# A change to a kernel

A Trainium2 kernel in Tile. Each change is traced through the code before it is run; then its result is given, and at the end why.

## The inputs

From the reference program:

~~~python
D_MODEL = 2048
BATCH = 1
SEQ = 256
DEPTH = 1
CHUNK = 64
D_MIX = D_MODEL
D_CONV = D_MIX // 2
D_SSM = D_MIX - D_CONV
CONV_WIDTH = 31
SSM_GROUP = 16
SSM_GROUPS = D_SSM // SSM_GROUP
SSM_STATE = 64
N_MEM = 256
MEM_HEADS = 4
MEM_HEAD_DIM = D_MODEL // MEM_HEADS
PEER_HEADS = 8
PEER_KEYS = 128
PEER_EXPERTS = PEER_KEYS * PEER_KEYS
PEER_DKEY = 128
PEER_HALF = PEER_DKEY // 2
PEER_TOPK = 16
PEER_BLOCK = 128
EPS = 1e-6
kernel_name = "hybrid_conv_s5_peer_memxattn"
F32 = jnp.float32
~~~

The reference program's inputs, by name, type and shape:

~~~text
x: float32 [1, 256, 2048]
mem: float32 [1, 256, 2048]
norm_mix_g: float32 [1, 2048]
w_in: float32 [1, 2048, 3072]
conv_w: float32 [1, 31, 1024]
conv_b: float32 [1, 1024]
conv_ln_g: float32 [1, 1024]
conv_ln_b: float32 [1, 1024]
ssm_lam_re: float32 [1, 64, 64]
ssm_lam_im: float32 [1, 64, 64]
ssm_log_dt: float32 [1, 64]
ssm_b_re: float32 [1, 64, 64, 16]
ssm_b_im: float32 [1, 64, 64, 16]
ssm_c_re: float32 [1, 64, 16, 64]
ssm_c_im: float32 [1, 64, 16, 64]
ssm_d: float32 [1, 1024]
ssm_glu_w: float32 [1, 1024, 1024]
grp_norm_conv_g: float32 [1, 1024]
grp_norm_ssm_g: float32 [1, 1024]
w_out: float32 [1, 2048, 2048]
norm_mem_g: float32 [1, 2048]
mem_norm_g: float32 [1, 2048]
w_q_mem: float32 [1, 2048, 2048]
w_kv_mem: float32 [1, 2048, 4096]
w_o_mem: float32 [1, 2048, 2048]
norm_ffn_g: float32 [1, 2048]
peer_w_q: float32 [1, 2048, 1024]
peer_keys: float32 [1, 8, 2, 128, 64]
peer_u: float32 [1, 16384, 2048]
peer_v: float32 [1, 16384, 2048]
final_norm_g: float32 [2048]
~~~

## The kernel

This version passes the check below. Parts that the changes do not touch are left out, as marked.

~~~python
import math
from contextlib import ExitStack
import concourse.bass as bass
import concourse.tile as tile
from concourse import mybir
from concourse.masks import make_identity
from concourse._compat import with_exitstack
F32 = mybir.dt.float32
F32R = mybir.dt.float32r
BF16 = mybir.dt.bfloat16
I32 = mybir.dt.int32
U32 = mybir.dt.uint32
AF = mybir.ActivationFunctionType
ALU = mybir.AluOpType
AX = mybir.AxisListType
PSUM = bass.MemoryType.PSUM
DRAM = bass.MemoryType.DRAM
P = 128
T = 256
NTT = T // P
D = 2048
KT = D // P
CH = 1024
CQ = CH // P
CW = 31
PAD = CW - 1
KG = 2
AHEAD = 500
S5_AHEAD = 700
NPAIR = 32
NS = 64
NH = 4
HD = D // NH
PH = 8
TOPK = 16
NSLOT = PH * TOPK
NB = 128
EPS = 1e-6
MAGIC = 12582912.0
TWO_PI_HI = 6.28125
TWO_PI_LO = 2.0 * math.pi - 6.28125
NEG = -3.0e38
GATHER_BUFS = 5
KD = 6
DU = KD * P
DG = D - DU
GROUPS = ((1, 1, 2, 2, 2), (2, 2, 2, 2))
GC = 576
GU = 64
DC = D - GC
COLS = [slice(c, min(c + 512, DC)) for c in range(0, DC, 512)]
NCH = len(COLS)
VG_BUFS = 6
VR_BUFS = 4
LRB = 4
NWHOLE = 1
POOL_M = 0
W_IN, W_K, W_V = True, True, True
TAIL_AT = 110
ROUTE_RATE = 2.9
DENSE_RATE = 1.0
BUILD_RATE = 2.9
R_X = "APAV"
R_BY = ("PAAA", "PAVPAPVA")
@with_exitstack
def trunk(ctx, tc, a, out, dbg=None):
    nc = tc.nc
    V, S, G, PE, SY = nc.vector, nc.scalar, nc.gpsimd, nc.tensor, nc.sync
    def bc(ap, shape):
        return ap.to_broadcast(shape)
    consts = ctx.enter_context(tc.tile_pool(name="consts", bufs=1))
    small = ctx.enter_context(tc.tile_pool(name="small", bufs=4))
    dram = ctx.enter_context(tc.tile_pool(name="dram", bufs=1, space=DRAM))
    ident = consts.tile([P, P], F32, name="ident")
    make_identity(nc, ident)
    ones = consts.tile([P, P], F32, name="ones")
    V.memset(ones, 1.0 / CH)
    eps_t = consts.tile([P, 1], F32, name="eps_t")
    V.memset(eps_t, EPS)
    iota = consts.tile([P, T], F32, name="iota")
    G.iota(iota.bitcast(I32), pattern=[[1, T]], base=0, channel_multiplier=0)
    V.tensor_copy(iota, iota.bitcast(I32))
    identb = consts.tile([P, P], BF16, name="identb")
    V.tensor_copy(identb, ident)
    negp = consts.tile([P, 1], F32, name="negp")
    G.iota(negp.bitcast(I32), pattern=[[0, 1]], base=0, channel_multiplier=-1)
    V.tensor_copy(negp, negp.bitcast(I32))
    h_dram = dram.tile([T, D], F32, name="h_dram")
    def split(hi, lo, src):
        S.copy(hi, src)
        V.tensor_sub(lo, src, hi.bitcast(F32))
    def row_bcast(vec):
        return bass.AP(tensor=vec.tensor, offset=vec.offset, ap=[[0, P], [1, D]])
    def rstd_of(dst, ssq, n):
        S.activation(dst, ssq, AF.Sqrt, bias=eps_t[: dst.shape[0]], scale=1.0 / n)
        V.reciprocal(dst, dst)
    def row_rstd(ssq, name):
        r = consts.tile([P, NTT], F32, name=name)
        V.tensor_reduce(r, ssq, axis=AX.X, op=ALU.add)
        rstd_of(r, r, D)
        return r
    wbx = ctx.enter_context(ExitStack())
    uctx = ctx.enter_context(ExitStack())
    with ExitStack() as wctx:
        atx = wctx.enter_context(ExitStack())
        wp = wctx.enter_context(tc.tile_pool(name="wp", bufs=3, side="right"))
        at = atx.enter_context(tc.tile_pool(name="at", bufs=1))
        psm = wctx.enter_context(tc.tile_pool(name="psm", bufs=3, space=PSUM))
        pst = wctx.enter_context(tc.tile_pool(name="pst", bufs=2, space=PSUM))
        def act_tiles(pool=None):
            pool = pool or at
            hi = [pool.tile([P, 4, T], F32R, name=f"aT_hi{j}") for j in range(KT // 4)]
            lo = [pool.tile([P, 4, T], F32R, name=f"aT_lo{j}") for j in range(KT // 4)]
            return hi, lo
        def whole_matmuls(ps, x, raw, j, begin, end, rows_out):
            for i in range(KG):
                k = (j - (KT // KG - NWHOLE)) * KG + i
                first, last = begin and i == 0, end and i == KG - 1
                if rows_out:
                    for tt in range(NTT):
                        PE.matmul(ps[tt], x[:, k, tt * P:(tt + 1) * P], raw[:, i, :], start=first, stop=last)
                else:
                    for cb in range(4):
                        PE.matmul(ps[cb // 2][:, cb % 2, :], raw[:, i, cb * P:(cb + 1) * P], x[:, k, :],
                                  start=first and cb % 2 == 0, stop=last and cb % 2 == 1, skip_group_check=True)
        def linear(x, w, c0, ncol, evac, rows_out, kt=KT, korder=None, pool_lo=False, ahead=AHEAD, whole=None):
            xh, xl = x
            js = korder or range(kt // KG)
            for n, c in enumerate(range(c0, c0 + ncol, 512)):
                ps = [psm.tile([P, 512] if rows_out else [P, 2, T], F32, name="mm", tag="mm") for _ in range(2)]
                for m, j in enumerate(js):
                    with tc.high_priority(offset=ahead):
                        raw = wp.tile([P, KG, 512], F32, name="w_raw", bufs=5)
                        SY.dma_start(raw, w[j * KG * P:(j + 1) * KG * P, c:c + 512].rearrange("(k p) c -> p k c", p=P))
                        full = whole is not None and j >= kt // KG - NWHOLE
                        if full:
                            whole_matmuls(ps, whole, raw, j, m == 0, m == len(js) - 1, rows_out)
                            continue
                        hi = wp.tile([P, KG, 512], F32R, name="w_hi")
                        lo = wp.tile([P, KG, 512], F32R, name="w_lo")
                        S.copy(hi, raw)
                        if pool_lo and m % 2 == POOL_M:
                            G.tensor_sub(raw, raw, hi.bitcast(F32))
                            S.copy(lo, raw)
                        else:
                            V.tensor_sub(lo, raw, hi.bitcast(F32))
                    for i in range(KG):
                        k = j * KG + i
                        first, last = m == 0 and i == 0, m == len(js) - 1 and i == KG - 1
                        ah, al = xh[k // 4][:, k % 4, :], xl[k // 4][:, k % 4, :]
                        if rows_out:
                            for tt in range(NTT):
                                o = ps[tt]
                                ts = slice(tt * P, (tt + 1) * P)
                                PE.matmul(o, ah[:, ts], hi[:, i, :], start=first, stop=False)
                                PE.matmul(o, ah[:, ts], lo[:, i, :], start=False, stop=False)
                                PE.matmul(o, al[:, ts], hi[:, i, :], start=False, stop=last)
                        else:
                            for cb in range(4):
                                o = ps[cb // 2][:, cb % 2, :]
                                wh = hi[:, i, cb * P:(cb + 1) * P]
                                wl = lo[:, i, cb * P:(cb + 1) * P]
                                PE.matmul(o, wh, ah, start=first and cb % 2 == 0, stop=False, skip_group_check=True)
                                PE.matmul(o, wh, al, start=False, stop=False, skip_group_check=True)
                                PE.matmul(o, wl, ah, start=False, stop=last and cb % 2 == 1, skip_group_check=True)
                for half in range(2):
                    evac(n, half, ps[half])
                yield n
        def run(g):
            for _ in g:
                pass
        h1_dram = dram.tile([P, NTT, D], F32, name="h1_dram")
        k_dram = dram.tile([P, KT, T], F32, name="k_dram")
        v_dram = dram.tile([P, NTT, D], F32, name="v_dram")
        with ExitStack() as mctx:
            rows = mctx.enter_context(tc.tile_pool(name="rows", bufs=1))
            mp = mctx.enter_context(tc.tile_pool(name="mp", bufs=1))
            s5w = mctx.enter_context(tc.tile_pool(name="s5w", bufs=2))
            psb = mctx.enter_context(tc.tile_pool(name="psb", bufs=1, space=PSUM))
            def load_norm(src, gain, name):
                ssq = consts.tile([P, NTT, 4], F32, name=f"ssq_{name}")
                x = act_tiles()
                xw = mp.tile([P, NWHOLE * KG, T], F32, name="x_whole")
                for n in range(4):
                    cs_ = slice(512 * n, 512 * n + 512)
                    xc = rows.tile([P, NTT, 512], F32, name="xc", bufs=2)
                    SY.dma_start(xc, src[:, cs_].rearrange("(t p) d -> p t d", p=P))
                    gb = rows.tile([P, 512], F32, name="gb", bufs=2)
                    SY.dma_start(gb, row_bcast(gain)[:, cs_])
                    for tt in range(NTT):
                        junk = rows.tile([P, 512], F32, name="sqj")
                        S.activation(junk, xc[:, tt, :], AF.Square, accum_out=ssq[:, tt, n:n + 1])
                    V.tensor_mul(xc, xc, bc(gb[:, None, :], [P, NTT, 512]))
                    for tt in range(NTT):
                        pt = pst.tile([P, 4, P], F32, name="pt", tag="pt")
                        for i in range(4):
                            PE.transpose(pt[:, i, :], xc[:, tt, i * P:(i + 1) * P], ident)
                        ts = slice(tt * P, (tt + 1) * P)
                        split(x[0][n][:, :, ts], x[1][n][:, :, ts], pt)
                        k0 = max(KT - NWHOLE * KG - 4 * n, 0)
# ... lines 201 to 203 left out
                r8 = small.tile([P, NTT], F32, name="r8")
                V.tensor_scalar(r8, r, float(CH), None, op0=ALU.mult)
                dg = mp.tile([P, NTT, P], F32, name="dg", bufs=1)
                pr = pst.tile([P, T], F32, name="pr", tag="pt")
                for tt in range(NTT):
                    V.tensor_scalar(dg[:, tt, :], ident, r8[:, tt:tt + 1], None, op0=ALU.mult)
                    PE.matmul(pr[:, tt * P:(tt + 1) * P], ones, dg[:, tt, :], start=tt == 0, stop=tt == 1,
                              skip_group_check=True)
                rb = mp.tile([P, T], F32, name="rstd_bc")
                V.tensor_copy(rb, pr)
                return x, xw, r, rb
            def scaled(dst, ps, rb):
                S.copy(dst, ps)
                G.tensor_mul(dst, dst, bc(rb[:, None, :], [P, 2, T]))
            xT, xW, _, rbx = load_norm(a["x"], a["norm_mix_g"], "x")
            uT = mp.tile([P, CQ, T], F32, name="uT")
            run(linear(xT, a["w_in"], 2 * CH, CH, lambda n, half, ps: V.tensor_mul(
                uT[:, 4 * n + 2 * half:4 * n + 2 * half + 2, :], ps, bc(rbx[:, None, :], [P, 2, T])), False, ahead=0))
            lamr = rows.tile([NPAIR, P], F32, name="lamr", tag="gb", bufs=2)
            SY.dma_start(lamr, a["ssm_lam_re"].rearrange("(j w) p -> j (w p)", w=2))
            lami = rows.tile([NPAIR, P], F32, name="lami", tag="gb", bufs=2)
            SY.dma_start(lami, a["ssm_lam_im"].rearrange("(j w) p -> j (w p)", w=2))
            ldt = mp.tile([NPAIR, 2], F32, name="ldt")
            SY.dma_start(ldt, a["ssm_log_dt"].rearrange("(j w) -> j w", w=2))
            dtt = mp.tile([NPAIR, 2], F32, name="dtt")
            S.activation(dtt, ldt, AF.Exp)
            pack = mp.tile([NPAIR, 4, P], F32, name="pack")
            dtb = bc(dtt[:, :, None], [NPAIR, 2, NS])
            V.tensor_copy(pack[:, 0, :], lamr)
            V.tensor_copy(pack[:, 1, :], lami)
# ... lines 234 to 237 left out
            ptp = pst.tile([P, 4, P], F32, name="pt", tag="pt")
            for i in range(4):
                PE.transpose(ptp[:, i, :NPAIR], pack[:, i, :], ident[:NPAIR, :NPAIR])
            lam = mp.tile([P, 4, NPAIR], F32, name="lam")
            V.tensor_copy(lam, ptp[:, :, :NPAIR])
            lr, li, er, ei = (lam[:, i, :] for i in range(4))
            sc = mp.tile([P, 16, NPAIR], F32, name="sc")
            def s(i):
                return sc[:, i, :]
            rad = mp.tile([P, NPAIR], F32, name="rad")
# ... lines 248 to 254 left out
            fh = mp.tile([P, NPAIR], F32R, name="fh")
            S.copy(fh, s(2))
            fl = mp.tile([P, NPAIR], F32, name="fl")
            V.tensor_sub(fl, s(2), fh.bitcast(F32))
            S.activation(s(3), s(2), AF.Sin, scale=6.283185)
            S.activation(s(4), s(2), AF.Sin, scale=math.pi)
            V.tensor_mul(s(5), s(4), s(4))
            V.tensor_scalar(s(5), s(5), -2.0, 1.0, op0=ALU.mult, op1=ALU.add)
# ... lines 263 to 278 left out
            BT = [mp.tile([P, 2, CQ, P], F32R, name=f"BT{i}") for i in range(2)]
            CT = mp.tile([P, 2, CQ, P], F32, name="CT")
            for half in range(2):
                js = slice(half * 16, half * 16 + 16)
                braw = rows.tile([P, 2, 16, 16], F32, name="braw", tag="xc", bufs=2)
                for i, nm in enumerate(("ssm_b_re", "ssm_b_im")):
                    SY.dma_start(braw[:, i], a[nm].rearrange("(j w) p h -> (w p) j h", w=2)[:, js, :])
                bbd = rows.tile([P, 2, 16, 2, 16], F32, name="bbd", tag="xc", bufs=2)
                V.memset(bbd, 0.0)
                tb = rows.tile([P, 2, 16, 16], F32, name="tb", tag="sqj")
                for i, (u, v, op) in enumerate(((cr, ci, ALU.subtract), (ci, cr, ALU.add))):
                    V.tensor_mul(tb[:, 0], braw[:, 0], bc(u[:, js, None], [P, 16, 16]))
                    V.tensor_mul(tb[:, 1], braw[:, 1], bc(v[:, js, None], [P, 16, 16]))
                    for w in range(2):
                        ws = slice(w * NS, (w + 1) * NS)
                        V.tensor_tensor(bbd[ws, i, :, w, :], tb[ws, 0], tb[ws, 1], op=op)
                for i in range(2):
                    pt = pst.tile([P, 4, P], F32, name="pt", tag="pt")
# ... lines 297 to 300 left out
            par_i = mp.tile([P, 1], I32, name="par_i")
            G.iota(par_i, pattern=[[0, 1]], base=0, channel_multiplier=1)
            V.tensor_scalar(par_i, par_i, 4, 1, op0=ALU.logical_shift_right, op1=ALU.bitwise_and)
            par = mp.tile([P, 2], F32, name="par")
            V.tensor_copy(par[:, 1:2], par_i)
            V.tensor_scalar(par[:, 0:1], par[:, 1:2], -1.0, 1.0, op0=ALU.mult, op1=ALU.add)
            for i, nm in enumerate(("ssm_c_re", "ssm_c_im")):
                craw = rows.tile([P, CQ, NS], F32, name="craw", tag="xc", bufs=2)
                SY.dma_start(craw, a[nm].rearrange("(q g) h p -> (g h) q p", q=CQ))
                cbd = rows.tile([P, CQ, 2, NS], F32, name="cbd", tag="xc", bufs=2)
# ... lines 311 to 313 left out
                for hh in range(2):
                    pt = pst.tile([P, 4, P], F32, name="pt", tag="pt")
                    for q in range(4):
                        PE.transpose(pt[:, q, :], cbd[:, hh * 4 + q].rearrange("p w s -> p (w s)"), ident)
                    S.copy(CT[:, i, hh * 4:hh * 4 + 4, :], pt)
            vecs = mp.tile([6 * CQ, P], F32, name="vecs")
            for i, nm in enumerate(("conv_b", "conv_ln_g", "conv_ln_b", "grp_norm_conv_g", "grp_norm_ssm_g",
                                    "ssm_d")):
                SY.dma_start(vecs[i * CQ:(i + 1) * CQ, :], a[nm].rearrange("(q p) -> q p", p=P))
            cw = rows.tile([CW, CH], F32, name="cw", tag="xc", bufs=2)
            SY.dma_start(cw, a["conv_w"])
            pt = pst.tile([P, 4, P], F32, name="pt", tag="pt")
            PE.transpose(pt[:, 0, :6 * CQ], vecs, ident[:6 * CQ, :6 * CQ])
            colv = mp.tile([P, 6, CQ], F32, name="colv")
            V.tensor_copy(colv.rearrange("p a q -> p (a q)"), pt[:, 0, :6 * CQ])
            cwT = mp.tile([P, CQ, CW], F32, name="cwT")
            for hh in range(2):
                pt = pst.tile([P, 4, P], F32, name="pt", tag="pt")
                for q in range(4):
                    qq = hh * 4 + q
                    PE.transpose(pt[:, q, :CW], cw[:, qq * P:(qq + 1) * P], ident[:CW, :CW])
                V.tensor_copy(cwT[:, hh * 4:hh * 4 + 4, :], pt[:, :, :CW])
            iot_c = mp.tile([P, T], F32, name="iot_c")
            V.tensor_scalar(iot_c, iota, -float(P), None, op0=ALU.add)
            cpad = mp.tile([P, CQ, PAD + T], F32, name="cpad")
            V.memset(cpad[:, :, :PAD], 0.0)
            def ev_a(n):
                return lambda _, half, ps: scaled(cpad[:, 4 * n + 2 * half:4 * n + 2 * half + 2, PAD:], ps, rbx)
            def ev_g(n):
                def f(_, half, ps):
                    sg = s5w.tile([P, 2, T], F32, name="sg", tag="sg")
                    scaled(sg, ps, rbx)
                    S.activation(sg, sg, AF.Sigmoid)
                    o = cpad[:, 4 * n + 2 * half:4 * n + 2 * half + 2, PAD:]
                    V.tensor_mul(o, o, sg)
                return f
            def s5_tables(q):
                shp = [P, 4, T]
                v = sn = s5w.tile(shp, F32, name="sn")
                w = s5w.tile(shp, F32, name="ph_w", bufs=1)
                n = cs = s5w.tile(shp, F32, name="cs")
                for i in range(4):
                    S.activation(v[:, i, :], iot_c, AF.Copy, scale=fh.bitcast(F32)[:, 4 * q + i:4 * q + i + 1])
                    S.activation(w[:, i, :], iot_c, AF.Copy, scale=fl[:, 4 * q + i:4 * q + i + 1])
                G.tensor_add(n, v, w)
                G.tensor_scalar(n, n, 1.0, MAGIC, op0=ALU.mult, op1=ALU.add)
# ... lines 360 to 362 left out
                V.tensor_scalar(v, v, 0.5, -0.5, op0=ALU.min, op1=ALU.max)
                S.activation(cs, v, AF.Sin, scale=math.pi)
                S.activation(sn, v, AF.Sin, scale=6.283185)
                S.activation(cs, cs, AF.Square, scale=math.sqrt(2.0))
                S.activation(cs, cs, AF.Copy, scale=-1.0, bias=1.0)
                return sn, cs
            def s5_body(q, tables):
                sn, cs = tables
                shp = [P, 4, T]
                zr = s5w.tile(shp, F32, name="zr", tag="s5a")
                zi = s5w.tile(shp, F32, name="zi", tag="s5b")
                t1 = s5w.tile(shp, F32, name="t1", tag="s5c", bufs=1)
                t2 = s5w.tile(shp, F32, name="t2", tag="s5d", bufs=1)
                uh, ul = (s5w.tile([P, T], F32R, name=nm, bufs=1) for nm in ("uh", "ul"))
                split(uh, ul, uT[:, q, :])
                for hh in range(2):
                    hs = slice(2 * hh, 2 * hh + 2)
                    bu = psb.tile([P, 2, 2, T], F32, name="bu")
                    for i in range(2):
                        for jj in range(2):
                            jl = 2 * hh + jj
                            ps = slice(32 * jl, 32 * jl + 32)
                            for b, x, st, sp in ((0, uh, True, False), (0, ul, False, False), (1, uh, False, True)):
                                PE.matmul(bu[:, jj, i, :], BT[b][ps, i, q, :], x[ps, :], start=st, stop=sp)
                    V.tensor_mul(zr[:, hs], bu[:, :, 0], cs[:, hs])
# ... lines 388 to 397 left out
                t3 = s5w.tile(shp, F32, name="t3", tag="s5c", bufs=1)
                t4 = s5w.tile(shp, F32, name="t4", tag="s5d", bufs=1)
# ... lines 400 to 403 left out
                yp = psb.tile([P, T], F32, name="yp")
# ... lines 405 to 411 left out
            def s5_next():
                q = s5["q"]
                if q < CQ:
                  with tc.high_priority(offset=S5_AHEAD):
                    now = s5["tables"]
                    s5["tables"] = s5_tables(q + 1) if q + 1 < CQ else None
                    s5_body(q, now)
                    s5["q"] = q + 1
# ... lines 420 to 425 left out
            def ev_k(n, half, ps):
                t = s5w.tile([P, 2, T], F32, name="kv_ev", tag="sg")
                scaled(t, ps, rbm)
                SY.dma_start(k_dram[:, 4 * n + 2 * half:4 * n + 2 * half + 2, :], t)
            def ev_v(n, tt, ps):
                t = s5w.tile([P, 512], F32, name="kv_ev", tag="sg")
                S.activation(t, ps, AF.Copy, scale=rstd_e[:, tt:tt + 1])
                SY.dma_start(v_dram[:, tt, 512 * n:512 * n + 512], t)
            for _ in linear(memT, a["w_kv_mem"], 0, D, ev_k, False, pool_lo=True, whole=memW if W_K else None):
                s5_next()
            kv_v = linear(memT, a["w_kv_mem"], D, D, ev_v, True, pool_lo=True, whole=memW if W_V else None)
            run(kv_v)
            for j in range(2):
                z = uT[:, 4 * j:4 * j + 4, :]
                S.activation(z, z, AF.Gelu_apprx_tanh)
            def chan_sum(parts):
                ps = pst.tile([P, T], F32, name="chs", tag="pt")
                for q in range(CQ):
                    PE.matmul(ps, ones, parts[q // 4][:, q % 4, :], start=q == 0, stop=q == CQ - 1)
                return ps
            def squares(src):
                out = []
                for j in range(2):
                    t = s5w.tile([P, 4, T], F32, name="sqh", tag="s5b")
                    S.activation(t, src[:, 4 * j:4 * j + 4, :], AF.Square)
                    out.append(t)
                return out
            def chan_rstd(ps):
                r = mp.tile([P, T], F32, name="ch_r", bufs=2)
                S.activation(r, ps, AF.Sqrt, bias=eps_t, scale=1.0)
                V.reciprocal(r, r)
                return r
            def group_norm(src, col, hi, lo):
                r = chan_rstd(chan_sum(squares(src)))
                for j in range(2):
                    for q in range(4 * j, 4 * j + 4):
                        V.scalar_tensor_tensor(src[:, q, :], src[:, q, :], colv[:, col, q:q + 1], r, op0=ALU.mult,
                                               op1=ALU.mult)
                    split(hi[j], lo[j], src[:, 4 * j:4 * j + 4, :])
            zs = ([s5w.tile([P, 4, T], F32R, name="zh", tag="sn") for _ in range(2)],
                  [s5w.tile([P, 4, T], F32R, name="zl", tag="cs") for _ in range(2)])
            for j in range(2):
                split(zs[0][j], zs[1][j], uT[:, 4 * j:4 * j + 4, :])
            def ev_glu(n, half, ps):
                sg = s5w.tile([P, 2, T], F32, name="sg", tag="sg")
                S.activation(sg, ps, AF.Sigmoid)
                o = uT[:, 4 * n + 2 * half:4 * n + 2 * half + 2, :]
                V.tensor_mul(o, o, sg)
# ... lines 474 to 476 left out
            def ev_half(n, tt, ps):
                t = rows.tile([P, 512], F32, name="xh", tag="xc", bufs=2)
                cs_ = slice(512 * n, 512 * n + 512)
                SY.dma_start(t, a["x"][tt * P:(tt + 1) * P, cs_])
                V.tensor_add(t, t, ps)
                SY.dma_start(h1_dram[:, tt, cs_], t)
            run(linear(yT, a["w_out"], 0, D, ev_half, True, korder=list(range(4, 8))))
            acc = mp.tile([P, CQ, T], F32, name="acc")
            for k in range(CW):
# ... lines 486 to 497 left out
            for q in range(CQ):
                S.activation(acc[:, q, :], acc[:, q, :], AF.Silu, bias=colv[:, 2, q:q + 1],
                             scale=colv[:, 1, q:q + 1])
            group_norm(acc, 3, yT[0][:2], yT[1][:2])
        at2 = wctx.enter_context(tc.tile_pool(name="at2", bufs=1, side="right", reuse_waits="tile"))
        psa = wctx.enter_context(tc.tile_pool(name="psa", bufs=2, space=PSUM))
        with ExitStack() as actx:
            ap_ = actx.enter_context(tc.tile_pool(name="ap", bufs=1, reuse_waits="tile"))
            h = ap_.tile([P, NTT, D], F32, name="h")
            for n in range(4):
                SY.dma_start(h[:, :, 512 * n:512 * n + 512], h1_dram[:, :, 512 * n:512 * n + 512])
            def gained(x, gain, ssq, spill=None):
                gbs = {}
                def ev(n, tt, ps):
                    cs_ = slice(512 * n, 512 * n + 512)
                    if tt == 0:
                        gbs[n] = ap_.tile([P, 512], F32, name="gb", bufs=2)
# ... lines 515 to 517 left out
                    hg = ap_.tile([P, 512], F32, name="hg", bufs=3)
# ... lines 519 to 524 left out
                    junk = ap_.tile([P, 512], F32, name="sqj")
                    S.activation(junk, o, AF.Square, accum_out=ssq[:, tt, n:n + 1])
                    pt = pst.tile([P, 4, P], F32, name="pt", tag="pt")
                    for i in range(4):
                        PE.transpose(pt[:, i, :], hg[:, i * P:(i + 1) * P], ident)
                    ts = slice(tt * P, (tt + 1) * P)
                    split(x[0][n][:, :, ts], x[1][n][:, :, ts], pt)
                return ev
            ssq_m = consts.tile([P, NTT, 4], F32, name="ssq_m")
            hT = act_tiles(at2)
            ev_h = gained(hT, a["norm_mem_g"], ssq_m)
            run(linear(yT, a["w_out"], 0, D, ev_h, True, korder=list(range(4))))
            rstd_m = row_rstd(ssq_m, "rstd_m")
            isc = 1.0 / math.sqrt(HD)
# ... lines 539 to 542 left out
            def hi_lo(shape, name):
                return [ap_.tile(shape, F32R, name=f"{name}{i}", bufs=1) for i in range(2)]
            def ev_q(hd, half, ps):
                if half == 0:
                    kT = hi_lo([P, 4, T], "kT")
                    vN = hi_lo([P, NTT, HD], "vN")
                    for x, src in ((kT, k_dram[:, 4 * hd:4 * hd + 4, :]), (vN, v_dram[:, :, hd * HD:(hd + 1) * HD])):
                        raw = ap_.tile(list(src.shape), F32, name="kv_raw", bufs=2)
                        SY.dma_start(raw, src)
                        split(*x, raw)
                    qTs[hd] = hi_lo([P, 4, T], "qT"), kT, vN
                qT, kT, vN = qTs[hd]
                split(qT[0][:, 2 * half:2 * half + 2, :], qT[1][:, 2 * half:2 * half + 2, :], ps)
                if half == 0:
                    return
                pT = hi_lo([P, NTT, T], "pT")
                for lt in range(NTT):
                    ls = slice(lt * P, (lt + 1) * P)
                    ss = psa.tile([P, T], F32, name="ss")
                    for k in range(4):
                        for x, y in terms:
                            PE.matmul(ss, qT[x][:, k, ls], kT[y][:, k, :], start=k == 0 and x + y == 0,
                                      stop=k == 3 and x == 1)
                    st = small.tile([P, 4], F32, name="sm_st")
                    V.reduce_max(st[:, 0:1], ss, axis=AX.X)
                    V.tensor_scalar(st[:, 1:2], st[:, 0:1], rstd_m[:, lt:lt + 1], -1.0, op0=ALU.mult, op1=ALU.mult)
                    e = ap_.tile([P, T], F32, name="e", bufs=2)
                    S.activation(e, ss, AF.Exp, bias=st[:, 1:2], scale=rstd_m[:, lt:lt + 1], accum_out=st[:, 2:3])
                    V.reciprocal(st[:, 3:4], st[:, 2:3])
                    V.tensor_scalar(e, e, st[:, 3:4], None, op0=ALU.mult)
                    pt = pst.tile([P, NTT, P], F32, name="ppt", tag="pt")
                    for mt in range(NTT):
                        PE.transpose(pt[:, mt, :], e[:, mt * P:(mt + 1) * P], ident)
                    split(pT[0][:, :, ls], pT[1][:, :, ls], pt)
                for d2 in range(2):
                    po = psa.tile([P, 2, T], F32, name="po", tag="ss")
                    for di in range(2):
                        d0 = (2 * d2 + di) * P
                        for mt in range(NTT):
                            for x, y in terms:
                                PE.matmul(po[:, di, :], vN[x][:, mt, d0:d0 + P], pT[y][:, mt, :],
                                          start=mt == 0 and di == 0 and x + y == 0,
                                          stop=mt == NTT - 1 and di == 1 and x == 1, skip_group_check=True)
                    split(oT[0][hd][:, 2 * d2:2 * d2 + 2, :], oT[1][hd][:, 2 * d2:2 * d2 + 2, :], po)
            kraw = ap_.tile([P, PH, 2, NS], F32, name="kraw")
            for hh in range(PH):
                SY.dma_start(kraw[:, hh], a["peer_keys"][hh].rearrange("s n k -> n s k"))
            kbd = at2.tile([P, PH, 2, P], F32, name="kbd")
            V.memset(kbd, 0.0)
            for g in range(2):
                pt = pst.tile([P, 4, P], F32, name="pt", tag="pt")
                for i in range(4):
                    PE.transpose(pt[:, i, :], kraw[:, 4 * g + i].rearrange("n s k -> n (s k)"), ident)
                V.tensor_copy(kbd[:NS, 4 * g:4 * g + 4, 0, :], pt[:NS])
                V.tensor_copy(kbd[NS:, 4 * g:4 * g + 4, 1, :], pt[NS:])
            run(linear(hT, a["w_q_mem"], 0, D, ev_q, False))
            ssq_f = consts.tile([P, NTT, 4], F32, name="ssq_f")
            fT = act_tiles(at2)
            hg_dram = dram.tile([P, NTT, D], F32, name="hg_dram")
            run(linear(oT, a["w_o_mem"], 0, D, gained(fT, a["norm_ffn_g"], ssq_f, hg_dram), True))
            rstd_f = row_rstd(ssq_f, "rstd_f")
        atx.close()
        ffn = wctx.enter_context(tc.tile_pool(name="ffn", bufs=1, side="right"))
        wb_p = wbx.enter_context(tc.tile_pool(name="wb_p", bufs=1))
        WB = wb_p.tile([P, NB, P], F32, name="WB")
        spare = [NB * P]
        def host(n):
            spare[0] -= n
            return WB.rearrange("p b t -> p (b t)")[:, spare[0]:spare[0] + n]
        rt = uctx.enter_context(tc.tile_pool(name="rt", bufs=1))
        up = uctx.enter_context(tc.tile_pool(name="up", bufs=1))
        gp = uctx.enter_context(tc.tile_pool(name="gp", bufs=GATHER_BUFS))
        hnF = up.tile([P, NTT, DG], F32, name="hnF")
        hnT = up.tile([P, KD, T], F32, name="hnT")
        eqs = [host(2 * TOPK * TOPK) for _ in range(2)]
        cands = host(2 * TOPK * TOPK)
        top_r = [host(n * PH * TOPK) for n in (2, 2, 2, 1, 2, 2)]
        sco = [host(PH * 2 * P).rearrange("p (h s n) -> p h s n", h=PH, s=2) for _ in range(NTT)][::-1]
        free_blocks = spare[0] // P
        def ev_pq(n, half, ps):
            qp = ffn.tile([P, 2, T], F32, name="qp", bufs=2)
            S.copy(qp, ps)
            hh = 4 * n + 2 * half
            for tt in range(NTT):
                ss = psa.tile([P, 2, 2 * P], F32, name="ss")
                for i in range(2):
                    PE.matmul(ss[:, i, :], qp[:, i, tt * P:(tt + 1) * P], kbd[:, hh + i].rearrange("p s n -> p (s n)"),
                              start=i == 0, stop=i == 1, skip_group_check=True)
                S.activation(sco[tt][:, hh:hh + 2].rearrange("p h s n -> p h (s n)"), ss, AF.Copy,
                             scale=rstd_f[:, tt:tt + 1])
        run(linear(fT, a["peer_w_q"], 0, PH * P, ev_pq, False))
        r8 = small.tile([P, NTT], F32, name="r8")
        V.tensor_scalar(r8, rstd_f, float(CH), None, op0=ALU.mult)
        dg = ffn.tile([P, NTT, P], F32, name="dg")
        pr = pst.tile([P, T], F32, name="pr", tag="pt")
        for tt in range(NTT):
            V.tensor_scalar(dg[:, tt, :], ident, r8[:, tt:tt + 1], None, op0=ALU.mult)
            PE.matmul(pr[:, tt * P:(tt + 1) * P], ones, dg[:, tt, :], start=tt == 0, stop=tt == 1,
                      skip_group_check=True)
        rbf = ffn.tile([P, T], F32, name="rbf")
        S.copy(rbf, pr)
        for n in range((KD + 3) // 4):
            w = min(KD - 4 * n, 4)
            o = hnT[:, 4 * n:4 * n + w, :]
            G.tensor_add(o, fT[0][n].bitcast(F32)[:, :w, :], fT[1][n].bitcast(F32)[:, :w, :])
            G.tensor_mul(o, o, bc(rbf[:, None, :], [P, w, T]))
        for tt in range(NTT):
            part = hnF[:, tt, :]
            SY.dma_start(part, hg_dram[:, tt, DU:])
            S.activation(part, part, AF.Copy, scale=rstd_f[:, tt:tt + 1])
    class Route:
        def __init__(self, tt):
            self.tt = tt
            self.mx, self.ix, self.ixf = (x.rearrange("p (h s k) -> p h s k", h=PH, s=2) for x in top_r[:3])
            self.pos = top_r[3].rearrange("p (h k) -> p h k", h=PH).bitcast(U32)
            self.ab, self.abf = (x.rearrange("p (s h k) -> p s h k", s=2, h=PH) for x in top_r[4:])
            self.ix, self.ab = self.ix.bitcast(U32), self.ab.bitcast(U32)
            self.tm = rt.tile([P, PH, TOPK], F32, name="tm", bufs=2)
            self.II = rt.tile([P, 2, PH, TOPK], F32, name="II", bufs=2)
            self.idx = rt.tile([P, PH, TOPK], I32, name="idx", bufs=2)
            self.uidx = rt.tile([P, PH, TOPK], I32, name="uidx", bufs=2)
            self.act = rt.tile([P, NSLOT], F32, name="act", bufs=2)
        def top16(self, vals, m16, i16):
            V.max(m16[:, 0:8], vals)
            yield
            V.max_index(i16[:, 0:8], m16[:, 0:8], vals)
            yield
            V.match_replace(vals, m16[:, 0:8], vals, NEG)
            yield
            V.max(m16[:, 8:16], vals)
            yield
            V.max_index(i16[:, 8:16], m16[:, 8:16], vals)
            yield
        def heads(self, g):
            start = sum(GROUPS[self.tt][:g])
            return start, GROUPS[self.tt][g]
        def group(self, g):
            h0, GH = self.heads(g)
            hs = slice(h0, h0 + GH)
            mx, ix, ixf, ab, abf, II, pos = self.mx, self.ix, self.ixf, self.ab, self.abf, self.II, self.pos
            for hh in range(h0, h0 + GH):
                for sd in range(2):
                    yield from self.top16(sco[self.tt][:, hh, sd, :], mx[:, hh, sd, :], ix[:, hh, sd, :])
            V.tensor_copy(ixf[:, hs], ix[:, hs])
            cand = cands[:, :GH * TOPK * TOPK].rearrange("p (h c) -> p h c", h=GH)
            for i in range(GH):
                hh = h0 + i
                shp = [P, TOPK, TOPK]
                V.tensor_tensor(cand[:, i, :].rearrange("p (x y) -> p x y", x=TOPK),
                                bc(mx[:, hh, 0, :, None], shp), bc(mx[:, hh, 1, None, :], shp), op=ALU.add)
                yield
                yield from self.top16(cand[:, i, :], self.tm[:, hh, :], pos[:, hh, :])
            V.tensor_scalar(ab[:, 0, hs], pos[:, hs], 4, None, op0=ALU.logical_shift_right)
            V.tensor_scalar(ab[:, 1, hs], pos[:, hs], 15, None, op0=ALU.bitwise_and)
            V.tensor_copy(abf[:, :, hs], ab[:, :, hs])
            for sd in range(2):
                eq = eqs[sd][:, :GH * TOPK * TOPK].rearrange("p (h k x) -> p h k x", h=GH, k=TOPK)
                shp = [P, GH * TOPK, TOPK]
                V.tensor_tensor(eq.rearrange("p h k x -> p (h k) x"),
                                bc(abf[:, sd, hs].rearrange("p h k -> p (h k)")[:, :, None], shp),
                                bc(iota[:, None, :TOPK], shp), op=ALU.is_equal)
                yield
                G.tensor_mul(eq, eq, bc(ixf[:, hs, sd, None, :], [P, GH, TOPK, TOPK]))
                yield
                V.tensor_reduce(II[:, sd, hs], eq, axis=AX.X, op=ALU.add)
                yield
            V.scalar_tensor_tensor(self.idx[:, hs], II[:, 0, hs], float(P), II[:, 1, hs], op0=ALU.mult, op1=ALU.add)
            V.tensor_scalar(self.uidx[:, hs], self.idx[:, hs], float(D // GU), float(DU // GU), op0=ALU.mult,
                            op1=ALU.add)
        def gates(self):
            gate = rt.tile([P, PH, TOPK], F32, name="gate")
            gs = rt.tile([P, 2, PH], F32, name="gs")
            V.tensor_sub(gate, self.tm, bc(self.tm[:, :, 0:1], [P, PH, TOPK]))
            S.activation(gate, gate, AF.Exp)
            yield
            V.tensor_reduce(gs[:, 0], gate, axis=AX.X, op=ALU.add)
            V.reciprocal(gs[:, 1], gs[:, 0])
            V.tensor_mul(gate, gate, bc(gs[:, 1, :, None], [P, PH, TOPK]))
            V.tensor_scalar(vidx[self.tt], self.idx.rearrange("p h k -> p (h k)"), float(D // GU), float(DC // GU),
                            op0=ALU.mult, op1=ALU.add)
            self.i2b = rt.tile([P, NSLOT], BF16, name="i2b", bufs=2)
            S.copy(self.i2b, self.II[:, 1].rearrange("p h k -> p (h k)"))
            yield
            pt = psu.tile([P, 3, P], F32, name="ptc", tag="pw")
# ... lines 727 to 729 left out
            self.tr = lr_p.tile([P, 3, P], F32, name="tr", bufs=2)
            S.copy(self.tr, pt)
            self.cT = lr_p.tile([P, P], F32, name="cT", bufs=2)
            self.dn = lr_p.tile([P, P], F32, name="dn", bufs=2)
            yield
        def act_rows(self):
            pt = psu.tile([P, P], F32, name="ptc", tag="pw")
            PE.transpose(pt, self.act, ident)
            self.aT = lr_p.tile([P, P], F32, name="aT", bufs=2)
            S.copy(self.aT, pt)
        def weigh(self, ts):
            dn = self.dn[:, ts]
            V.tensor_add(dn, dn, self.aT[:, ts])
            S.activation(dn, dn, AF.Gelu_apprx_tanh)
            V.tensor_mul(self.cT[:, ts], dn, self.tr[:, 0, ts])
        def coefs(self):
            pt = psu.tile([P, P], F32, name="ptc", tag="pw")
            PE.transpose(pt, self.cT, ident)
            S.copy(coef[self.tt], pt)
        def dots(self, g, each):
            table = a["peer_u"].rearrange("e (q c) -> (e q) c", c=GU)
            h0, GH = self.heads(g)
            for hh in range(h0, h0 + GH):
                for k in range(TOPK):
                    u = gp.tile([P, DG], F32, name="u")
                    G.indirect_dma_start(out=u, out_offset=None, in_=table,
                                         in_offset=bass.IndirectOffsetOnAxis(ap=self.uidx[:, hh, k:k + 1], axis=0))
                    j = hh * TOPK + k
                    V.scalar_tensor_tensor(u, u, 1.0, hnF[:, self.tt, :], op0=ALU.mult, op1=ALU.mult,
                                           accum_out=self.act[:, j:j + 1])
                    each()
    coef = [consts.tile([P, NSLOT], F32, name=f"coef{tt}") for tt in range(NTT)]
    vidx = [consts.tile([P, NSLOT], I32, name=f"vidx{tt}") for tt in range(NTT)]
    wa_p = ctx.enter_context(tc.tile_pool(name="wa_p", bufs=1, side="right", reuse_waits="tile"))
    lr_x = ctx.enter_context(ExitStack())
    lr_p = lr_x.enter_context(tc.tile_pool(name="lr_p", bufs=LRB, side="right", reuse_waits="tile"))
    psx = ctx.enter_context(ExitStack())
    psu = psx.enter_context(tc.tile_pool(name="psu", bufs=2, space=PSUM))
    W = [wa_p.tile([P, NB, P], F32, name="WA"), WB]
    def dense():
        for b in range(NB):
            if b == free_blocks - free_blocks % 2:
                run(routing)
            raw = lr_p.tile([P, DU], F32, name="raw", bufs=4)
            SY.dma_start(raw, a["peer_u"][b * P:(b + 1) * P, :DU])
            pt = psu.tile([P, KD, P], F32, name="ut")
            for k in range(KD):
                PE.transpose(pt[:, k, :], raw[:, k * P:(k + 1) * P], ident)
            ut = lr_p.tile([P, KD, P], F32, name="ut", bufs=2)
            S.copy(ut, pt)
            if b % 2 == 0:
                ps = psu.tile([P, 2, T], F32, name="sy")
            for k in range(KD):
                PE.matmul(ps[:, b % 2, :], ut[:, k, :], hnT[:, k, :], start=k == 0 and b % 2 == 0,
                          stop=k == KD - 1 and b % 2 == 1, skip_group_check=True)
            if b % 2:
                for tt in range(NTT):
                    S.copy(W[tt][:, b - 1:b + 1, :], ps[:, :, tt * P:(tt + 1) * P])
            yield
    def one_hot(R, i1T, t, by):
        if by == "P":
            G.tensor_scalar(R, iota[:, :P], i1T[:, t:t + 1], 1.0, op0=ALU.is_equal, op1=ALU.mult)
        elif by == "A":
            S.activation(R, iota[:, :P], AF.Abs, bias=i1T[:, t:t + 1], scale=-1.0)
            S.activation(R, R, AF.Relu, bias=1.0, scale=-1.0)
        else:
            V.tensor_scalar(R, iota[:, :P], i1T[:, t:t + 1], None, op0=ALU.is_equal)
    def extract(route, g):
        R = lr_p.tile([P, 4, P], F32, name="R", tag="raw", bufs=4)
        pb = psu.tile([P, 4, P], F32, name="pb", tag="ut")
        for i in range(4):
            PE.matmul(pb[:, i, :], bc(identb[:, 4 * g + i:4 * g + i + 1], [P, P]), route.i2b, start=i == 0, stop=i == 3,
                      skip_group_check=True)
            one_hot(R[:, i, :], route.tr[:, 1], 4 * g + i, R_X[i])
        yield
        E = lr_p.tile([P, 4, P], F32, name="E", tag="ut", bufs=2)
        S.activation(E, pb, AF.Abs, bias=negp[:, 0:1], scale=1.0)
        S.activation(E, E, AF.Relu, bias=1.0, scale=-1.0)
        yield
        y = psu.tile([P, 4, P], F32, name="y", tag="sy")
        for i in range(4):
            PE.matmul(y[:, i, :], E[:, i, :], W[route.tt][:, :, 4 * g + i], start=i == 0, stop=i == 3,
                      skip_group_check=True)
        yield
        for i in range(4):
            junk = lr_p.tile([P, P], BF16, name="junk", bufs=1)
# ... lines 816 to 819 left out
    def build(route, g, R=None, by=None):
        i1T, i2T = route.tr[:, 1], route.tr[:, 2]
        if by:
            R = lr_p.tile([P, 4, P], F32, name="R", tag="raw", bufs=4)
        pw = psu.tile([P, 4, P], F32, name="pw")
        for i in range(4):
            t = 4 * g + i
            L = lr_p.tile([P, P], F32, name="L")
            if by:
                one_hot(R[:, i, :], i1T, t, by[t % len(by)])
            V.tensor_scalar(L, iota[:, :P], i2T[:, t:t + 1], route.cT[:, t:t + 1], op0=ALU.is_equal, op1=ALU.mult)
            PE.matmul(pw[:, i, :], L, R[:, i, :], start=i == 0, stop=i == 3, skip_group_check=True)
            if i % 2:
                yield
# ... lines 834 to 836 left out
    def route_all():
        for tt in range(NTT):
            if tt:
                routes[tt] = Route(tt)
            for g in range(len(GROUPS[tt])):
                yield from routes[tt].group(g)
                ready.add((tt, g))
    class Pace:
        def __init__(self, gen, rate):
            self.gen, self.rate, self.due = gen, rate, 0.0
        def __call__(self):
            self.due += self.rate
            while self.due >= 1.0:
                self.due -= 1.0
                next(self.gen, None)
    def settle():
# ... lines 853 to 857 left out
        for g in range(P // 4):
            R = yield from extract(r, g)
            r.weigh(slice(4 * g, 4 * g + 4))
            if last:
                yield from build(r, *last)
# ... lines 863 to 873 left out
    dense_gen = dense()
    paces = (Pace(routing, ROUTE_RATE), Pace(dense_gen, DENSE_RATE))
    def each_a():
        for p in paces:
            p()
# ... lines 879 to 882 left out
    settling = settle()
    pace = Pace(settling, BUILD_RATE)
    for g in range(len(GROUPS[1])):
        while (1, g) not in ready:
# ... lines 887 to 890 left out
    routes[1].act_rows()
    routes[1].weigh(slice(0, P))
    for g in range(P // 4):
        run(build(routes[1], g, by=R_BY[1]))
    routes[1].coefs()
    uctx.close()
    vraw_p = ctx.enter_context(tc.tile_pool(name="vraw_p", bufs=VR_BUFS, reuse_waits="tile"))
    psx.close()
    lr_x.close()
    pacc_a = ctx.enter_context(tc.tile_pool(name="pacc_a", bufs=1, space=PSUM, reuse_waits="tile"))
    vs = ctx.enter_context(tc.tile_pool(name="vs", bufs=2, reuse_waits="tile"))
    vg = ctx.enter_context(tc.tile_pool(name="vg", bufs=VG_BUFS, reuse_waits="tile"))
    pacc_b = ctx.enter_context(tc.tile_pool(name="pacc_b", bufs=1, space=PSUM, reuse_waits="tile"))
    acc = [p.tile([P, NCH, 512], F32, name="acc") for p in (pacc_a, pacc_b)]
    accg = [vs.tile([P, GC], F32, name=f"accg{tt}", bufs=1) for tt in range(NTT)]
    for tt in range(NTT):
        SY.dma_start(accg[tt], h_dram[tt * P:(tt + 1) * P, DC:])
    def gathered():
        table = a["peer_v"].rearrange("e (q c) -> (e q) c", c=GU)
        for tt in range(NTT):
            for j in range(NSLOT):
                v = vg.tile([P, GC], F32, name="v")
                G.indirect_dma_start(out=v, out_offset=None, in_=table,
                                     in_offset=bass.IndirectOffsetOnAxis(ap=vidx[tt][:, j:j + 1], axis=0))
                V.scalar_tensor_tensor(accg[tt], v, coef[tt][:, j:j + 1], accg[tt], op0=ALU.mult, op1=ALU.add)
                yield
    def used(tt, i):
        b = 8 + i * (D // P)
        return W[tt][:, b:b + D // P, :].rearrange("p b t -> p (b t)")
    h3, sq = ([used(tt, i) for tt in range(NTT)] for i in range(2))
    gF = used(0, 2)
    def load_tail():
        SY.dma_start(gF, row_bcast(a["final_norm_g"]))
        for tt in range(NTT):
            SY.dma_start(h3[tt][:, :DC], h_dram[tt * P:(tt + 1) * P, :DC])
    gathering = gathered()
    done = 0
    for b in range(NB):
        if b == TAIL_AT:
            load_tail()
        wh = vs.tile([P, NTT, P], F32R, name="wh")
        wl = vs.tile([P, NTT, P], F32R, name="wl")
        for tt in range(NTT):
            split(wh[:, tt, :], wl[:, tt, :], W[tt][:, b, :])
        vr = vraw_p.tile([P, DC], F32, name="vr")
        SY.dma_start(vr, a["peer_v"][b * P:(b + 1) * P, :DC])
        vh = vs.tile([P, DC], F32R, name="vh")
        vl = vs.tile([P, DC], F32R, name="vl")
        split(vh, vl, vr)
        for tt in range(NTT):
# ... lines 941 to 948 left out
    for tt in range(NTT):
        st = small.tile([P, NCH + 3], F32, name="rms_st")
# ... lines 951 to 958 left out
        rstd_of(st[:, NCH + 2:NCH + 3], st[:, NCH + 1:NCH + 2], D)
        for c, cs_ in enumerate([slice(DC, D)] + COLS):
            if c % 2:
                S.activation(sq[tt][:, cs_], h3[tt][:, cs_], AF.Copy, scale=st[:, NCH + 2:NCH + 3])
            else:
                V.tensor_scalar(sq[tt][:, cs_], h3[tt][:, cs_], st[:, NCH + 2:NCH + 3], None, op0=ALU.mult)
            SY.dma_start(out[tt * P:(tt + 1) * P, cs_], sq[tt][:, cs_])
_SHAPES = {
    "x": (T, D), "mem": (T, D), "norm_mix_g": (D,), "w_in": (D, 3 * CH), "conv_w": (CW, CH), "conv_b": (CH,),
    "conv_ln_g": (CH,), "conv_ln_b": (CH,), "ssm_lam_re": (64, NS), "ssm_lam_im": (64, NS), "ssm_log_dt": (64,),
    "ssm_b_re": (64, NS, 16), "ssm_b_im": (64, NS, 16), "ssm_c_re": (64, 16, NS), "ssm_c_im": (64, 16, NS),
    "ssm_d": (CH,), "ssm_glu_w": (CH, CH), "grp_norm_conv_g": (CH,), "grp_norm_ssm_g": (CH,), "w_out": (D, D),
    "norm_mem_g": (D,), "mem_norm_g": (D,), "w_q_mem": (D, D), "w_kv_mem": (D, 2 * D), "w_o_mem": (D, D),
    "norm_ffn_g": (D,), "peer_w_q": (D, PH * P), "peer_keys": (PH, 2, P, NS), "peer_u": (P * P, D),
    "peer_v": (P * P, D), "final_norm_g": (D,),
}
def kernel(**inputs):
# ... lines 976 to 980 left out
    for name, shape in _SHAPES.items():
        arr = np.ascontiguousarray(inputs[name]).reshape(shape)
        arrays[f"in_{name}"] = arr
        aps[name] = nc.dram_tensor(f"in_{name}", shape, F32, kind="ExternalInput").ap()
    out = nc.dram_tensor("out_0", (T, D), F32, kind="ExternalOutput").ap()
    with tile.TileContext(nc, schedule_with_timeline_sim=True) as tc:
        trunk(tc, aps, out)
    r = run_bass_kernel_spmd(nc, [arrays], core_ids=[0])
    return r.results[0]["out_0"].reshape(1, T, D)
~~~

## The check

Each version is built for the chip and then run in the instruction-level simulator with its race detector on. The run must end, and the outputs must be finite and agree with the reference within bounds. A version can fail by a data race, a semaphore race, a deadlock, NaN or inf, wrong values, a read of memory that it has not written, or a refusal by the build. The simulator fills memory that was never written with NaN and refuses most reads of bytes that still belong to an earlier tile. Tile gives a tile its slot at its first write; tiles of one tag take their slots in the order in which the code first writes them, while other ready work may be reordered; a deadlock over slots is found when the kernel is built. The race detector takes semaphore waits and drains, with what follows from them, as order. Queue order serves between TensorE's matmuls and transposes, except in the row-tile case below; on another engine it does not order a compute instruction's write after an earlier compute instruction's read, whatever the distance. It also counts as data races, when nothing orders them, two engines on one PSUM bank and 32-partition quadrant, reads included; two matmuls from different row tiles of one tiling mode into one bank and quadrant; and two Pool instructions in which different Q7 cores both read or both write the same 16 partitions, the cores being counted from each operand's start partition. A wait on an engine's compute instruction covers its earlier compute instructions. Most reads of SBUF or PSUM bytes last written under another tensor's name are refused, padding included.

## Change 1, to the kernel above

~~~diff
--- before.py
+++ after.py
@@ -41,7 +41,7 @@
 TWO_PI_LO = 2.0 * math.pi - 6.28125
 NEG = -3.0e38
 GATHER_BUFS = 5
-KD = 6
+KD = 4
 DU = KD * P
 DG = D - DU
 GROUPS = ((1, 1, 2, 2, 2), (2, 2, 2, 2))
@@ -58,8 +58,8 @@
 W_IN, W_K, W_V = True, True, True
 TAIL_AT = 110
 ROUTE_RATE = 2.9
-DENSE_RATE = 1.0
-BUILD_RATE = 2.9
+DENSE_RATE = 1.3
+BUILD_RATE = 3.5
 R_X = "APAV"
 R_BY = ("PAAA", "PAVPAPVA")
 @with_exitstack
@@ -587,14 +587,12 @@
             kraw = ap_.tile([P, PH, 2, NS], F32, name="kraw")
             for hh in range(PH):
                 SY.dma_start(kraw[:, hh], a["peer_keys"][hh].rearrange("s n k -> n s k"))
-            kbd = at2.tile([P, PH, 2, P], F32, name="kbd")
-            V.memset(kbd, 0.0)
+            kT8 = at2.tile([P, PH, P], F32, name="kT8")
             for g in range(2):
                 pt = pst.tile([P, 4, P], F32, name="pt", tag="pt")
                 for i in range(4):
                     PE.transpose(pt[:, i, :], kraw[:, 4 * g + i].rearrange("n s k -> n (s k)"), ident)
-                V.tensor_copy(kbd[:NS, 4 * g:4 * g + 4, 0, :], pt[:NS])
-                V.tensor_copy(kbd[NS:, 4 * g:4 * g + 4, 1, :], pt[NS:])
+                V.tensor_copy(kT8[:, 4 * g:4 * g + 4, :], pt)
             run(linear(hT, a["w_q_mem"], 0, D, ev_q, False))
             ssq_f = consts.tile([P, NTT, 4], F32, name="ssq_f")
             fT = act_tiles(at2)
@@ -623,23 +621,25 @@
             qp = ffn.tile([P, 2, T], F32, name="qp", bufs=2)
             S.copy(qp, ps)
             hh = 4 * n + 2 * half
-            for tt in range(NTT):
-                ss = psa.tile([P, 2, 2 * P], F32, name="ss")
-                for i in range(2):
-                    PE.matmul(ss[:, i, :], qp[:, i, tt * P:(tt + 1) * P], kbd[:, hh + i].rearrange("p s n -> p (s n)"),
-                              start=i == 0, stop=i == 1, skip_group_check=True)
-                S.activation(sco[tt][:, hh:hh + 2].rearrange("p h s n -> p h (s n)"), ss, AF.Copy,
-                             scale=rstd_f[:, tt:tt + 1])
+            for sd in range(2):
+                ss = psa.tile([P, NTT, 2, P], F32, name="ss")
+                ks = slice(sd * NS, sd * NS + NS)
+                for tt in range(NTT):
+                    for i in range(2):
+                        PE.matmul(ss[:, tt, i, :], qp[ks, i, tt * P:(tt + 1) * P], kT8[ks, hh + i, :],
+                                  start=tt + i == 0, stop=tt + i == 2, skip_group_check=True)
+                for tt in range(NTT):
+                    S.activation(sco[tt][:, hh:hh + 2, sd, :], ss[:, tt], AF.Copy, scale=rstd_f[:, tt:tt + 1])
         run(linear(fT, a["peer_w_q"], 0, PH * P, ev_pq, False))
         r8 = small.tile([P, NTT], F32, name="r8")
         V.tensor_scalar(r8, rstd_f, float(CH), None, op0=ALU.mult)
-        dg = ffn.tile([P, NTT, P], F32, name="dg")
+        dg = ffn.tile([P, NTT, P], F32, name="dg", tag="rbf")
         pr = pst.tile([P, T], F32, name="pr", tag="pt")
         for tt in range(NTT):
             V.tensor_scalar(dg[:, tt, :], ident, r8[:, tt:tt + 1], None, op0=ALU.mult)
             PE.matmul(pr[:, tt * P:(tt + 1) * P], ones, dg[:, tt, :], start=tt == 0, stop=tt == 1,
                       skip_group_check=True)
-        rbf = ffn.tile([P, T], F32, name="rbf")
+        rbf = ffn.tile([P, T], F32, name="rbf", tag="qp", bufs=2)
         S.copy(rbf, pr)
         for n in range((KD + 3) // 4):
             w = min(KD - 4 * n, 4)
~~~

### Trace

1. The diff, hunk by hunk.
- `KD` 6→4: DU = 512, DG = 1536; touches `hnF`, `hnT`, `u`, `raw`, `ut`, PSUM tag "ut", `uidx`.
- `DENSE_RATE` 1.3, `BUILD_RATE` 3.5: pacing of `dense_gen` and `settling`.
- `kbd` and its memset go; `kT8` [P, 8, 128] is filled by one copy per `g`.
- `ev_pq`: per `sd`, one `ss` [P, 2, 2, 128] from `psa`, four K=64 matmuls, two activations into `sco`.
- `dg` takes tag "rbf"; `rbf` takes tag "qp", bufs=2.

2. `kT8`. `pt[:, i, :]` is the transpose of `kraw[:, h]` as n × (s k), so partition s·64+k, column n. `kT8[ks, h, :]` with `ks` = 0:64 or 64:128 is side `sd` of head h, which is what `kbd` held in its two diagonal blocks. g=0 writes heads 0..3, g=1 heads 4..7, all 128 partitions, so no zero fill is needed. The removed memset ordered only `kbd`. `qp[ks, i, tt·128:…]` starts at the same partition as `kT8[ks, …]`, and the product is tokens × keys. Both operands are fp32 SBUF, output fp32 PSUM: legal.

3. Flags in `ss`. The tile is 2·2·128·4 = 2048 B, one bank. Order (tt,i): (0,0), (0,1), (1,0), (1,1); tt+i = 0, 1, 1, 2. `start` is true only on (0,0), `stop` only on (1,1). The Trainium skill, "PSUM — Partial Sum Buffer", states that a first matmul clears the written-bits of the whole bank on the quadrants it writes, and that later groups in disjoint columns then overwrite. M=128 covers all four quadrants, and the columns are 0, 128, 256, 384. Each output is an overwrite, so the values are right.

4. Row tiles. sd=0 uses rows 0..63, sd=1 rows 64..127: two row tiles of one mode. Could they write one bank unordered? `psa` has bufs=2, and each `sd` calls `psa.tile(... name="ss")` anew. Each `ev_pq` call takes two tiles, so sd=0 and sd=1 sit in different slots; call (n=0, half=0) takes A, B, call (0,1) takes two again, through call (1,1). Within one tile all four matmuls share `ks`. A slot that passes to the next tile is given only after release of the old one, and release follows its two `S.activation` reads. Those reads wait on the old matmuls, and the new first matmul waits on the reads. Even when a slot changes from sd=1 to sd=0, the old and new matmuls are joined by semaphores through ScalarE. The later three matmuls follow the first on TensorE in the same row tile. The 128-row `linear` matmuls write `psm` banks, not `psa`. The line `ss = psa.tile([P, NTT, 2, P], ...)` inside `for sd` closes this.

5. Readers of `ss`. Both reads are on ScalarE, so no second reading engine shares the bank. The read of `ss[:, 0]` against the matmuls into `ss[:, 1]`: all four are traced before both activations, and Tile serializes same-bank pairs of two engines within a tensor. Output `sco[tt][:, hh:hh+2, sd, :]` is [P, 2, 128], matching `ss[:, tt]`. hh = 0, 2, 4, 6 with sd = 0, 1 and tt = 0, 1 cover all of `sco` before `top16` reads it. The scale `rstd_f[:, tt]` is per token partition, as before.

6. Tags in `ffn`. `dg` alone now carries "rbf", one slot of 1024 B. `rbf` [P, 256] is 1024 B in a "qp" slot of 2048 B. Writes under "qp" in code order: four `qp` tiles, then `rbf`. `rbf` needs the third `qp` released; its readers are the eight matmuls of call (1,0), which wait on `ss` slots, which wait on ScalarE activations. Could `S.copy(rbf, pr)` block those activations? Tile places the copy only once the slot is free, and the activations do not depend on `rbf`, so no cycle forms. `rbf` is written whole under its own name before `G.tensor_mul` reads `rbf[:, None, :]`, 256 columns only; the slot's other half is never read.

7. `KD` = 4 in the preparation. `range((4+3)//4)` = one trip, n=0, w=4: `hnT[:, 0:4]` = `fT[0][0]` + `fT[1][0]`, columns 0..511 of the features. `hnF[:, tt]` loads `hg_dram[:, tt, 512:]`, 1536 wide, equal to DG. `uidx` = idx·32 + 8; the table has rows of 64, so the gather starts at column 512 and runs 1536 to column 2048. For idx = 16383: row 524264, plus 24 rows = 524288, exactly the table's end. Values stay below 2^24. Dense part plus gathered part cover 0..2047 once.

8. Shared tags in `lr_p` and `psu`. `raw` is [P, 512], 2048 B; `R` under tag "raw" is [P, 4, 128], 2048 B. `ut` and `E` are both 2048 B. PSUM "ut" falls from 3072 B (two banks) to one bank, and `pb` fills one bank. The four transposes into `pt` write disjoint columns, and `S.copy(ut, pt)` reads all four after they are written. `ps` "sy" keeps start at k=0 of even b, stop at k=3 of odd b. PSUM use drops.

9. SBUF. Growth per partition: `hnF` 2·256·4 = 2 KiB, `u` 5·1 KiB = 5 KiB; `hnT` falls 2 KiB: left side +5 KiB. Right side while `wctx` is open: `kT8` 4 KiB against `kbd` 8 KiB, `ffn` from 4+1+1 to 4+1 KiB: −5 KiB. The net there is 0. After `wctx` closes: `raw` −4 KiB, `ut` −2 KiB against +5 KiB: −1 KiB. `rt` is unchanged. `uctx.close()` frees `up` and `gp` before the last phase. No phase grows.

10. Pacing. The driving loops, `settle`, and parts of `build`, `extract` and `gained` are left out. `sco` and the routing buffers live in the top of `WB`: `spare` = 16384 − 1024 − 512 − 1408 − 4096 = 9344, `free_blocks` = 73. Could faster `dense` overwrite them early? At b = 72, `run(routing)` drains the routing generator before any write to `W[1][:, 72:]`. At rate 1.3 that point comes at about call 56 instead of 73; routing then completes earlier, `ready` holds every group, and later `next(self.gen, None)` calls do nothing. `Route(1)` is created while tile 0's dots run; its `rt` tiles have bufs=2, and the shared `top_r` views are no longer read by dots, which use `uidx`. `dense` needs 128 steps: 99 calls at 1.3, within the 128 dots of tile 0. `settle` advances 3.5 yields per dot; generator order is unchanged, and an exhausted generator is harmless.

11. Weighing. No printed line gives a certain fault. The riskiest new access is the pair of 64-row matmul groups into PSUM, closed by the per-`sd` `ss = psa.tile(...)` and the release through ScalarE reads. Lesser risks are pool placement with zero net SBUF growth and the builder's treatment of row-tiled matmuls. The version is expected to pass.

Verdict before the run: it passes the check (chance of passing: 77 in 100).

### Result

The version passed the check.

## Why change 1 passed

A near version failed with a data race:

~~~text
PsumBankConflict: PSUM bank conflict (core 0): PE WRITE(ss_7970) and the earlier PE WRITE(ss_7970) both use PSUM bank 5, partitions 0-31, and nothing orders them: the earlier instruction is PE instruction #4813 and engine PE is only synchronized with PE instructions through #4803. PSUM collision: two Tensor Engine matmuls from different row tiles (stationary operands at SBUF partitions 0 and 64, tiling mode 64x128) write the same PSUM bank quadrant (partitions 0-127 and 0-127) without ordering. The PE array runs different row tiles of one tiling mode concurrently; on trn2 this is NRT error 1004 (PSUM_COLLISION) at 4 or more fp32 columns per matmul and silently wrong sums at 1-2 columns.
[cut]
~~~

From that version to this one:

~~~diff
--- before.py
+++ after.py
@@ -622,13 +622,13 @@
             S.copy(qp, ps)
             hh = 4 * n + 2 * half
-            for tt in range(NTT):
-                ss = psa.tile([P, 2, 2, P], F32, name="ss")
-                for i in range(2):
-                    for sd in range(2):
-                        ks = slice(sd * NS, sd * NS + NS)
-                        PE.matmul(ss[:, i, sd, :], qp[ks, i, tt * P:(tt + 1) * P], kT8[ks, hh + i, :],
-                                  start=i + sd == 0, stop=i + sd == 2, skip_group_check=True)
-                S.activation(sco[tt][:, hh:hh + 2], ss, AF.Copy,
-                             scale=rstd_f[:, tt:tt + 1])
+            for sd in range(2):
+                ss = psa.tile([P, NTT, 2, P], F32, name="ss")
+                ks = slice(sd * NS, sd * NS + NS)
+                for tt in range(NTT):
+                    for i in range(2):
+                        PE.matmul(ss[:, tt, i, :], qp[ks, i, tt * P:(tt + 1) * P], kT8[ks, hh + i, :],
+                                  start=tt + i == 0, stop=tt + i == 2, skip_group_check=True)
+                for tt in range(NTT):
+                    S.activation(sco[tt][:, hh:hh + 2, sd, :], ss[:, tt], AF.Copy, scale=rstd_f[:, tt:tt + 1])
         run(linear(fT, a["peer_w_q"], 0, PH * P, ev_pq, False))
         r8 = small.tile([P, NTT], F32, name="r8")
~~~

The riskiest place is `ev_pq`. With `kT8` in place of the zero-filled `kbd`, each score matmul contracts over 64 partitions: `ks = slice(sd * NS, sd * NS + NS)` gives 0:64 for sd=0 and 64:128 for sd=1, two row tiles of one tiling mode. The Trainium skill, "PSUM — Partial Sum Buffer", states that different row tiles cannot use one bank at the same time, that software has to synchronize them, and that such a collision gave error 1004 on trn2 at 4 or more fp32 columns per matmul.

The line that keeps it right is `ss = psa.tile([P, NTT, 2, P], F32, name="ss")` inside `for sd in range(2)`. Each `ss` is 2·2·128·4 = 2048 B, one bank, and its four matmuls share one `ks`. A slot passes to the next tile only after the `S.activation` reads of the old one, so a change of row tile on a bank is ordered through ScalarE.

The near version took `ss` per `tt`, with `for sd` innermost, so `ss[:, i, 0, :]` and `ss[:, i, 1, :]` went into one bank with queue order only. The message matches: both writes are to `ss_7970` in bank 5, stationary operands at partitions 0 and 64, mode 64x128. It does not give `i`; the pair is likely the first two matmuls of a tile.

The trace in hindsight. Step 4 decided it: it saw the two row tiles and closed the risk on the `psa.tile` call inside `for sd`, the placement that the near version lacks.

Step 10 rested on left-out driving loops and `settle`; its counts (call 56, "128 dots of tile 0") assume one pace call per dot. Its "about call 56" is call 57 when counted exactly: b = 72 begins at the 73rd step of `dense_gen`, and 56 calls at rate 1.3 give 72 steps. Step 9 summed growth only, without pool totals. The result settles the two doubts of step 11 for the build and the simulator: the pools fit, and the 64-row matmuls were accepted. A chip: not run.

To carry over. When a change cuts a matmul's contraction into partition slices such as 0:64 and 64:128, check that all matmuls of one tiling mode writing one PSUM bank and quadrant use the same slice, and that a bank passes to the other slice only through a wait or an explicit drain. Queue order on TensorE does not serve across row tiles of one tiling mode that write one PSUM bank and quadrant.
